# A change to a kernel

A Trainium2 kernel in raw Bass. Each change is traced through the code before it is run; then its result is given, and at the end why.

## The inputs

From the reference program:

~~~python
D_MODEL = 1024
BATCH = 1
SEQ = 512
DEPTH = 2
DEC_BATCH = 8
DEC_SEQ = 16
PAST_LEN = 512
CHUNK = 64
N_AB = (DEPTH + 1) // 2
N_ATT = DEPTH // 2
D_A = D_MODEL // 2
HEAD_A = 64
H_A = D_A // HEAD_A
DECAY_LORA = 64
AAA_LORA = 64
GATE_LORA = 128
A_COLS = 3 * D_A + DECAY_LORA + AAA_LORA + GATE_LORA
LNX_EPS = 64e-5
D_B = D_MODEL - D_A
GROUP_CH = 16
N_GROUPS = D_B // GROUP_CH
P_STATE = 64
AB_COLS = A_COLS + D_B
HEAD_DIM = 64
N_HEADS = D_MODEL // HEAD_DIM
N_KV = 4
GQ = N_HEADS // N_KV
WINDOW = 128
WIN_CHUNKS = WINDOW // CHUNK
WIN_BUF = min(WINDOW, PAST_LEN)
QKV_COLS = (N_HEADS + 2 * N_KV) * HEAD_DIM
SCALE = HEAD_DIM ** -0.5
D_FF = 4 * D_MODEL
RMS_EPS = 1e-6
kernel_name = 'hybrid_rwkv7_s5_swa_stream_step'
~~~

The reference program's inputs, by name, type and shape:

~~~text
x_prompt: float32 [1, 512, 1024]
x_sample: float32 [8, 16, 1024]
state_rwkv: float32 [1, 8, 8, 64, 64]
state_shift: float32 [1, 8, 1792]
state_ssm_re: float32 [1, 8, 32, 64]
state_ssm_im: float32 [1, 8, 32, 64]
cache_k: float32 [1, 8, 128, 4, 64]
cache_v: float32 [1, 8, 128, 4, 64]
norm_mix: float32 [2, 1024]
norm_ffn: float32 [2, 1024]
ab_w_in: float32 [1, 1024, 2304]
ab_mu: float32 [1, 1792]
rwkv_w0: float32 [1, 512]
rwkv_w2: float32 [1, 64, 512]
rwkv_a0: float32 [1, 512]
rwkv_a2: float32 [1, 64, 512]
rwkv_g2: float32 [1, 128, 512]
rwkv_k_k: float32 [1, 512]
rwkv_k_a: float32 [1, 512]
rwkv_r_k: float32 [1, 8, 64]
rwkv_lnx_w: float32 [1, 512]
rwkv_lnx_b: float32 [1, 512]
s5_lam_re: float32 [1, 32, 64]
s5_lam_im: float32 [1, 32, 64]
s5_log_dt: float32 [1, 32]
s5_b_re: float32 [1, 32, 64, 16]
s5_b_im: float32 [1, 32, 64, 16]
s5_c_re: float32 [1, 32, 16, 64]
s5_c_im: float32 [1, 32, 16, 64]
s5_d: float32 [1, 512]
s5_w_glu: float32 [1, 512, 512]
ab_w_out: float32 [1, 1024, 1024]
att_w_qkv: float32 [1, 1024, 1536]
att_q_norm: float32 [1, 64]
att_k_norm: float32 [1, 64]
att_sinks: float32 [1, 16]
att_w_out: float32 [1, 1024, 1024]
ffn_w1: float32 [2, 1024, 4096]
ffn_w2: float32 [2, 4096, 1024]
~~~

## The kernel

This version passes the check below. Parts that the changes do not touch are left out, as marked.

~~~python
from contextlib import ExitStack
import concourse.bass as bass
from concourse import mybir
F32 = mybir.dt.float32
F32R = mybir.dt.float32r
ALU = mybir.AluOpType
ACT = mybir.ActivationFunctionType
AX = mybir.AxisListType
P = 128
D = 1024
KT = D // P
NP_TOK, NB, ST = 512, 8, 16
T = NP_TOK + NB * ST
HALF = T // 2
# ... lines 15 to 39 left out
IN_TILES = [12, 13, 14, 15, 16, 17, 0, 1, 4, 5, 8, 9, 2, 3, 6, 7, 10, 11]
# ... lines 41 to 50 left out
C_L1, C_U1, C_LV = C_I64 + 64, C_I64 + 128, C_I64 + 192
C_ROW = C_LV + 5 * 64
# ... lines 53 to 56 left out
def hybrid_step(nc, xT, w, prm, cst, shift, w2a2, g2, wglu, bc5, h05, s0, ckT, cv, cko, cvo,
                y, o_shift, o_srw, o_prw, o_s5p, o_s5s, o_kv, o_ck, o_cv):
    with ExitStack() as ctx:
        def sb(name, shape, dt=F32, c=ctx):
            return c.enter_context(nc.sbuf_tensor(name, shape, dt))
        PS = ctx.enter_context(nc.psum_tensor("PS", [P, 8, 512], F32))
# ... lines 63 to 65 left out
        CS = sb("CS", [P, CST_COLS])
# ... lines 67 to 72 left out
        with ExitStack() as c0:
            GM = sb("GM", [P, 5 * 512], F32, c0)
            TT = sb("TT", [P, 5 * 256], F32, c0)
# ... lines 76 to 85 left out
        XHB, XLB = HH[:, 0:KT], HH[:, KT:2 * KT]
        with ExitStack() as c3:
            with ExitStack() as c10:
# ... lines 89 to 94 left out
                XM = sb("XM", [P, 5 * 128], F32, c10)
# ... lines 96 to 116 left out
            with ExitStack() as c5:
# ... lines 118 to 121 left out
                TP = sb("TP", [P, 5, T], F32, c5)
# ... lines 123 to 183 left out
        I64 = CS[:, C_I64:C_I64 + 64]
# ... lines 185 to 189 left out
        def half_mask(at):
            return CS[:, at:at + 64]
# ... lines 192 to 195 left out
        def sem(name):
            return ctx.enter_context(nc.semaphore(name))
# ... lines 198 to 234 left out
        lx_done, xm_ready, lt_done = sem("lx_done"), sem("xm_ready"), sem("lt_done")
        tt_first, tt_ready = sem("tt_first"), sem("tt_ready")
        au_done, au_ready, ro_done, o0_ready = (sem("au_done"), sem("au_ready"), sem("ro_done"),
                                                          sem("o0_ready"))
        um_ready, gh_done, gh_ready = sem("um_ready"), sem("gh_done"), sem("gh_ready")
        shifted, rate_ready, bo_ready = sem("shifted"), sem("rate_ready"), sem("bo_ready")
        gs_done, gs_ready, se_done, se_ready = sem("gs_done"), sem("gs_ready"), sem("se_done"), sem("se_ready")
        st_done, st_ready = sem("st_done"), sem("st_ready")
        oo_done, o_ready, ln_sum, ln_sq, ln_sd, ab_out = (sem("oo_done"), sem("o_ready"), sem("ln_sum"),
                                                          sem("ln_sq"), sem("ln_sd"), sem("ab_out"))
        qk_inv, qk_spread = sem("qk_inv"), sem("qk_spread")
        qk_sq, qk_sum, qk_rms, qk_ready = sem("qk_sq"), sem("qk_sum"), sem("qk_rms"), sem("qk_ready")
        v_pad, kd_ready, cache_in, vw_tr, vw_ready = (sem("v_pad"), sem("kd_ready"), sem("cache_in"), sem("vw_tr"),
                                                      sem("vw_ready"))
        qs_ready, ks_ready, ks_in = sem("qs_ready"), sem("ks_ready"), sem("ks_in")
        x_spilled = sem("x_spilled")
        sc_done, sm_sub, sm_exp, sm_p = sem("sc_done"), sem("sm_sub"), sem("sm_exp"), sem("sm_p")
        pt_tr, pt_ready, pv_done, o_hi, o_lo = sem("pt_tr"), sem("pt_ready"), sem("pv_done"), sem("o_hi"), sem("o_lo")
        stored = sem("stored")
        AO = N_IN + N_OUT + 4 * N_FF + N_QKV
        block = ctx.enter_context(nc.Block())
        def sequencer(eng, s):
            n = [0]
            def o(ins):
                n[0] += 1
                ins.then_inc(s, 1)
                eng.wait_ge(s, n[0])
            return o
        stages, at = {}, 0
        for name, n in (("in", N_IN), ("out", N_OUT), ("up00", N_FF), ("dn00", N_FF), ("up01", N_FF), ("dn01", N_FF),
                        ("qkv", N_QKV), ("ao", N_OUT), ("up10", N_FF), ("dn10", N_FF), ("up11", N_FF), ("dn11", N_FF)):
            stages[name] = (at, n)
            at += n
        assert at == SLOTS
        def unit0(name):
            return 2 * stages[name][0]
        def end_unit(name):
            return 2 * sum(stages[name])
        NORM_UNIT = {1: lambda k: unit0("out") + k + 1, 2: lambda k: unit0("dn01") + 2 * k + 2,
                     3: lambda k: unit0("ao") + k + 1}
        NORM_AT = {0: 0, 1: 2, 2: 3, 3: 4}
        GROUPS = [(0, 1), (2, 3), (4,)]
        BANK = [0, 2, 4]
        LEVELS = [5, 5, 3]
        LV_PAIR = sum(LEVELS)
        TOK_ORDER, TOK_BANK = [4, 0, 1, 2, 3], [4, 5, 4, 5, 4]
        NST = NCH - 1
        def place(t):
            return (t // 2, t % 2, 2) if t < 4 else (2, 0, 1)
        def gm_at(t, hh, a):
            g, i, n = place(t)
            return 1024 * g + 256 * (hh * n + i) + 64 * a
        def tt_at(t, a, hh):
            g, i, n = place(t)
            return 512 * g + 256 * i + 128 * a + 64 * hh
# ... lines 290 to 295 stand in the diff
        def group_banks(g, at):
            n = len(GROUPS[g])
            return PS[:, BANK[g]:BANK[g] + 2, at:at + 64 * n].rearrange("p c (i k) -> p i c k", k=64)
        def wa_bank(p, low):
            return 4 if p == 0 else 6
        LN_AT = 272
        def kk_at(p):
            return 0 if p == 0 else 256
        def kk_back_bank(p):
            return 4 if p == 0 else 6
        def bonus_bank(p):
            return 2 if p == 0 else 6
        def ln_bank(p):
            return 4 if p == NPAIR - 1 else 6
        def active(l):
            return [g for g in range(3) if LEVELS[g] > l]
        def lvn(p, l, g):
            return p * LV_PAIR + sum(len(active(m)) for m in range(l)) + active(l).index(g)
        @block.sync
        def _(sp):
            sp.dma_start(PR[:, :], prm).then_inc(params_in, 16)
            sp.dma_start(X[:, 0], xT[:, 0]).then_inc(x_in[0], 16)
            sp.dma_start(WR[:, 0], w[0]).then_inc(w_in[0], 16)
            for k in range(1, KT):
                sp.dma_start(X[:, k], xT[:, k]).then_inc(x_in[k], 16)
            sp.dma_start(CS[:, 0:2 * P], cst[:, 0:2 * P]).then_inc(ones_in, 16)
            sp.dma_start(WR[:, 1], w[1]).then_inc(w_in[1], 16)
            sp.dma_start(CS[:, 2 * P:C_RST], cst[:, 2 * P:C_RST]).then_inc(cst_in, 16)
            def load(i):
                for r in range(2):
                    sp.wait_ge(w_split, 4 * i + (2 * r - 2))
                    sp.dma_start(WR[:, r], w[bass.ds(2 * i + r, 1)].rearrange("a p c -> p (a c)")).then_inc(w_in[r], 16)
            def load_in(n):
                sp.wait_ge(w_split, 2 * n - 2)
                sp.dma_start(WR[:, n % 2], w[n]).then_inc(w_in[n % 2], 16)
            def toeplitz(j5):
                sp.wait_ge(gs5_evac, j5 + 1)
                sp.dma_start(GD[j5], GS5).then_inc(gd_out, 16)
                sp.wait_ge(gd_out, 16 * (j5 + 1))
                if j5 > 0:
                    sp.wait_ge(y5_done, j5)
                rows = GD[j5].rearrange("(g c) x -> c g x", c=16)
                for n in range(L5):
                    sp.dma_start(TOE[16 * (7 - n):16 * (8 - n), :, 16 * n:P], rows[:, :, 0:P - 16 * n]).then_inc(toe_in, 16)
            load_in(2)
            load_in(3)
            load_in(4)
            load_in(5)
            toeplitz(0)
            load_in(6)
            load_in(7)
# ... lines 347 to 375 left out
        @block.gpsimd
        def _(pool):
# ... lines 378 to 388 left out
            def mix(tile, dst):
# ... lines 390 to 393 left out
                o(gt(dst, dst, prm_col("mu", tile).broadcast_to((P, T)), M))
                gt(dst[:, 0:NP_TOK], dst[:, 0:NP_TOK], Z[:, tile, 1:1 + NP_TOK], A)
                return gt(ds_, ds_, zp[:, :, 1:1 + ST], A)
            def masked(a, src):
                four = (P, 4, 2, 64)
                return gt(TM3[:, a].rearrange("p b (h k) -> p b h k", h=2), src.unsqueeze(1).broadcast_to(four),
                          ROWM.unsqueeze(2).unsqueeze(3).broadcast_to(four), M).then_inc(um_ready, 1)
# ... lines 401 to 431 left out
        @block.tensor
        def _(pe):
# ... lines 434 to 446 left out
            def slot_as_ready(name, xh, xl, kt, wait, order, L=None):
# ... lines 448 to 456 left out
                for n, k in enumerate(order):
# ... lines 458 to 477 left out
            def slot(name, i, u, xh, xl, kt, first=None, between=None):
# ... lines 479 to 483 left out
                for j in range(2):
                    bank = first[j] if first else 2 * j
                    if name == "in" and i == 2:
                        pe.wait_ge(unit_evac, j + 1)
                    elif bank < 4:
                        pe.wait_ge(unit_evac, 2 * i + (2 * s0 + j - 1))
                    if bank == 4:
                        pe.wait_ge(rms_ready, 1)
                    for h in (range(2) if kt == KT else [j]):
                        out = PS[:, bank + (h if kt == KT else 0), 0:HALF]
# ... lines 494 to 570 left out
            def halves(bank, a, x):
                for h in range(2):
                    last = mm(PS[:, bank + h, 0:HALF], a, x[:, h * HALF:(h + 1) * HALF], start=True, stop=True)
# ... lines 574 to 593 left out
            for j5, at in enumerate(((10, 21), (13, 15), (15, 15), (17, 6))):
                for j in range(4):
                    S5_AT[at[0], at[1] + 9 * j] = (s5_y, j5, j)
            S5_AT[LORA_AT[0]], S5_AT[LORA_AT[1]] = (wa, 0, 0), (wa, 0, 1)
            def beside(i):
                def part(n):
                    at = (2 * i + (n - 1) // 48, (n - 1) % 48 + 1)
                    if at in S5_AT:
                        step, *what = S5_AT[at]
# ... lines 603 to 643 left out
                pe.wait_ge(bonus_in, p + 1)
                if p > 0:
                    pe.wait_ge(b_ready, p + 1)
                else:
                    pe.wait_ge(unit_evac, 2 * N_IN)
                if p > 0:
                    pe.wait_ge(*((glu_tanh, 2) if p == 1 else (ab_out, p - 1)))
                halves(bonus_bank(p), BD, BO[p % 3]).then_inc(bonus_sum, 1)
            QUADS = [(c, hh) for c in range(2) for hh in range(2)]
            def half(x):
                return slice(64 * x, 64 * x + 64)
            def chain(p, c):
                pe.wait_ge(st_ready, p * NCH + c)
                if c == 1:
                    pe.wait_ge(o0_ready, p + 1)
                for hh in range(2):
                    last = mm(PS[half(hh), 6, (c % 2) * CH:(c % 2 + 1) * CH], GH[half(hh), 0, c], SG[half(hh), c], start=True, stop=True)
                last.then_inc(st_done, 1)
            def outputs(p):
                pe.wait_ge(st_ready, (p + 1) * NCH)
                pe.wait_ge(se_ready, p + 1)
                if p + 1 < NPAIR:
                    pe.wait_ge(glu_tanh, 2 * p + 4)
                for c in range(NCH):
                    for hh in range(2):
                        mm(PS[half(hh), 6 + c // 5, (c % 5) * CH:(c % 5 + 1) * CH], SG[half(hh), c],
                           RT(p)[half(hh), c * CH:(c + 1) * CH], start=True, stop=True)
                for s in range(NB):
                    a = NP_TOK + s * ST
                    for hh in range(2):
                        last = mm(PS[half(hh), 7, a - HALF:a - HALF + ST], S0[half(hh), s], RT(p)[half(hh), a:a + ST],
                                  start=True, stop=True)
                last.then_inc(oo_done, 1)
            def by_token(p, i):
                t = TOK_ORDER[i]
                cols, b = slice(t * P, (t + 1) * P), TOK_BANK[i]
                if i >= 2:
                    pe.wait_ge(tok_ready, 5 * p + i - 1)
                tr(PS[:, b, 0:P], BETA[:, cols], IDN)
                tr(PS[:, b, P:2 * P], KAPPA(p)[:, cols], IDN)
                tr(PS[:, b, 2 * P:3 * P], RKV[:, 2, cols], IDN)
                tr(PS[:, b, 3 * P:4 * P], ARS[p % 2][:, t, 0], IDN).then_inc(tr_done, 1)
            def gram(p, g):
                n = len(GROUPS[g])
                for i, t in enumerate(GROUPS[g]):
                    for a, x in enumerate((BETA, KAPPA(p))):
                        for c, hh in QUADS:
                            at, tok = 256 * i + P * a, slice(t * P + 64 * c, t * P + 64 * c + 64)
                            last = mm(PS[half(c), BANK[g] + hh, at:at + P], x[half(hh), tok], ARS[p % 2][half(hh), t, :, half(c)],
                                      start=True, stop=True)
                last.then_inc(gram_done, 1)
            def first_level(p, g):
# ... lines 696 to 704 stand in the diff
                pe.wait_ge(tok_ready, 5 * p + 5)
                if p > 0:
                    pe.wait_ge(o_ready, p)
                else:
                    pe.wait_ge(g_out, 4)
                for t in range(5):
                    for hh in range(2):
                        at, gm = P * (t % 4) + 64 * hh, gm_at(t, hh, 2)
                        for c in range(2):
                            last = mm(PS[half(c), 6 + t // 4, at:at + 64], GM[half(c), gm:gm + 64], TOK[half(c), t, 2, half(hh)],
                                      start=True, stop=True)
                last.then_inc(u0_done, 1)
            def level_x(p, l):
                for g in active(l):
# ... lines 719 to 744 stand in the diff
                pe.wait_ge(u0_ready, p + 1)
                for i, t in enumerate(GROUPS[g]):
                    for hh in range(2):
                        at, t1 = 256 * i + P * hh, tt_at(t, 1, hh)
                        for c in range(2):
                            last = mm(PS[half(c), BANK[g], at:at + P], TT[half(c), t1:t1 + 64], TOK[half(c), t, 3:5, half(hh)],
                                      start=True, stop=True)
                last.then_inc(au_done, 1)
            def reads(p, g):
                for i, t in enumerate(GROUPS[g]):
                    for c, hh in QUADS:
                        br = gm_at(t, hh, 1)
                        mm(PS[half(hh), BANK[g] + c, 64 * i:64 * i + 64], AU[half(c), t, hh, 0], GM[half(c), br:br + 64],
                           start=True, stop=True)
            def tile_gh(p, g):
                pe.wait_ge(au_ready, 3 * p + g + 2)
                reads(p, g)
                for i, t in enumerate(GROUPS[g]):
                    at, ah = 256 + 64 * i, 384 + 64 * i
                    for c, hh in QUADS:
                        mm(PS[half(hh), BANK[g] + c, at:at + 64], AU[half(c), t, hh, 0], TOK[half(c), t, 0, half(hh)],
                           start=True, stop=True)
                    for c, hh in QUADS:
                        mm(PS[half(hh), BANK[g] + c, ah:ah + 64], TOK[half(c), t, 0, half(hh)], AU[half(c), t, hh, 1],
                           start=True, stop=False)
                    for c, hh in QUADS:
                        last = mm(PS[half(hh), BANK[g] + c, ah:ah + 64], TOK[half(c), t, 1, half(hh)], TOK[half(c), t, 2, half(hh)],
                                  start=False, stop=True)
                last.then_inc(gh_done, 1)
            def outputs_in(p):
                pe.wait_ge(*((bonus_ready, p + 2) if p + 1 < NPAIR else (ab_out, p)))
                for t in range(5):
                    for c, hh in QUADS:
                        br = gm_at(t, hh, 1)
                        mm(PS[half(hh), 6 + c, 64 * t:64 * t + 64], AU[half(c), t, hh, 1], GM[half(c), br:br + 64],
                           start=True, stop=False)
                    for c, hh in QUADS:
                        kr = gm_at(t, hh, 3)
                        last = mm(PS[half(hh), 6 + c, 64 * t:64 * t + 64], TOK[half(c), t, 2, half(hh)],
                                  GM[half(c), kr:kr + 64], start=False, stop=True)
                last.then_inc(ro_done, 1)
            def sample_g(p):
                pe.wait_ge(au_ready, 3 * p + 1)
                if p + 1 < NPAIR:
                    pe.wait_ge(kk_norm, p + 2)
                if p > 0:
                    pe.wait_ge(ln_sd, p)
                reads(p, 2)
                pe.wait_ge(um_ready, 3 * p + 1)
                for c, hh in QUADS:
# ... lines 795 to 931 left out
            def query_sums(p):
                pe.wait_ge(qk_sq, 2 * p + 4)
                for m in range(2):
                    for t in range(5):
                        at = 10 * m + 2 * t
                        last = mm(PS[:, 2, at:at + 2], SC[:, m, t * P:(t + 1) * P], BD[:, 0:P:64], start=True, stop=True)
# ... lines 938 to 1099 left out
        @block.scalar
        def _(act):
            o = sequencer(act, act_seq)
            fn = nc.scalar.activation
            def halves(bank):
                return PS[:, bank:bank + 2, 0:HALF]
            def h2(ap):
                return ap.rearrange("p (h t) -> p h t", h=2)
            def norm(L, n):
                xh = XHB if L == 0 else XH
                for k in range(KT):
# ... lines 1111 to 1117 left out
                    fn(xh[:, k], X[:, k], ACT.Copy, scale=prm_col("g", 8 * L + k)).then_inc(xn_hi, 1)
# ... lines 1119 to 1146 left out
            def transposed_powers(j5):
                for ri in range(2):
# ... lines 1149 to 1151 left out
                    fn(M1[:, ri].rearrange("p j c -> p (j c)"), PS[:, 4 + ri, :], ACT.Copy).then_inc(m1_ready, 1)
            def inputs_apart(j5):
# ... lines 1154 to 1156 left out
                for g in range(2):
                    q = slice(64 * g, 64 * g + 64)
                    last = fn(BBP[q, :, :, 16 * g:16 * g + 16], BB[q, :, 4 * j5:4 * j5 + 4], ACT.Copy)
                last.then_inc(bbp_ready, 1)
            def ends(j5):
# ... lines 1162 to 1165 left out
                fn(RHO[:, :, 1:NCP], S5[:, 10, 4 * j5:4 * j5 + 4].unsqueeze(2).broadcast_to((P, 4, NCP - 1)), ACT.Copy)
                for ri in range(2):
                    act.wait_ge(xs_done, 2 * j5 + ri + 1)
                    fn(XS[:, ri].rearrange("p j c -> p (j c)"), PS[:, 4 + ri, 0:4 * NC5], ACT.Copy).then_inc(xs_evac, 1)
# ... lines 1170 to 1184 left out
            def low_ranks():
# ... lines 1186 to 1188 left out
                fn(TL[:, 1], TL[:, 1], ACT.Copy, bias=0.5, scale=0.5).then_inc(lora_act, 1)
# ... lines 1190 to 1204 left out
                gelu_tanh(0)
                inputs_apart(2)
                u_in(3)
                transposed_powers(2)
                ends(2)
                gelu_square(1)
                gelu_tanh(1)
                transposed_powers(3)
                ends(3)
                inputs_apart(3)
                gelu_square(2)
                gelu_tanh(2)
                act.dma_start(W2[:, :], w2a2).then_inc(lora_w_in, 16)
                act.dma_start(RST, cst[:, C_RST:CST_COLS]).then_inc(rst_in, 16)
                act.wait_ge(hs_ready, 4)
                act.dma_start(o_s5p, HE[:, :, :]).then_inc(stored, 16)
                act.dma_start(o_s5s, HB[:, :, 2]).then_inc(stored, 16)
                low_ranks()
                squares(0)
                low_rank(0, 0)
                low_rank(0, 1)
                decays(0)
                kk_root(0)
                gelu_square(3)
                gelu_tanh(3)
                act.wait_ge(zl_ready, 1)
                act.dma_start(o_shift, ZL[:, :, :]).then_inc(stored, 16)
            def glu(j, h):
                act.wait_ge(glu_done, 2 * j + h + 1)
                fn(GO[j][:, h * HALF:(h + 1) * HALF], PS[:, 7, 0:HALF], ACT.Tanh, scale=0.25).then_inc(glu_tanh, 1)
            def squares(p):
                act.wait_ge(mixed, 2 * p + 2)
                if p == 0:
                    act.wait_ge(stored, 16 * 4)
                else:
                    act.wait_ge(feat_ready, p)
                fn(TP[:, 4], RKV[:, 1], ACT.Square, scale=prm_col("k_k", p)).then_inc(kk_sq, 1)
            def low_rank(p, low):
                act.wait_ge(wa_done, 2 * p + low + 1)
                fn(h2(TP[:, 2 + low]), halves(wa_bank(p, low)), ACT.Tanh, bias=HP[:, 4 * low + p:4 * low + p + 1],
                   scale=0.5).then_inc(wa_act, 1)
            def kk_root(p):
                act.wait_ge(kk_sum, p + 1)
                fn(KN[:, 0:10], PS[:, 5, kk_at(p):kk_at(p) + 10], ACT.Sqrt).then_inc(kk_norm, 1)
            def decays(p):
                act.wait_ge(cs_ready, p + 1)
                fn(TP[:, 0], TP[:, 0], ACT.Exp)
                o(fn(TP[:, 2], TP[:, 1], ACT.Exp))
                fn(TP[:, 1], TP[:, 1], ACT.Exp, scale=-1.0).then_inc(decay_exp, 1)
            def level_t(p, l):
# ... lines 1255 to 1265 stand in the diff
                fn(TOK[:, 4, 4], PS[:, 7, 0:P], ACT.Copy).then_inc(u0_ready, 1)
            def tile_au(p, at, g):
                t0, n = GROUPS[g][0], len(GROUPS[g])
                act.wait_ge(au_done, 3 * p + at + 1)
                fn(AU[:, t0:t0 + n].rearrange("p i h a k -> p (i h a k)"), PS[:, BANK[g], 0:256 * n],
                   ACT.Copy).then_inc(au_ready, 1)
            def tile_o0(p):
                act.wait_ge(ro_done, p + 1)
                fn(O0.rearrange("p (i c k) -> p i c k", c=2, k=64), PS[:, 6:8, 0:HALF].rearrange("p c (i k) -> p i c k", k=64),
                   ACT.Copy).then_inc(o0_ready, 1)
            def finish_center(p):
                act.wait_ge(ln_sum, 3 * p + 1)
                fn(h2(LC(p)), halves(ln_bank(p)), ACT.Copy)
                fn(h2(LO(p)), halves(ln_bank(p)), ACT.Square).then_inc(ln_sq, 1)
            def rate_in(p):
                act.wait_ge(wa_act, 2 * p + 1)
                fn(TP[:, 0], TP[:, 2], ACT.Copy, bias=-0.5 * EXPM05, scale=-0.5 * EXPM05).then_inc(rate_ready, 1)
            def bonus_bias(p):
                act.wait_ge(bonus_ready, p + 1)
                fn(BO[p % 3], BO[p % 3], ACT.Identity, bias=prm_col("lnb", p)).then_inc(bo_ready, 1)
            def mix_shift(tile, dst):
                ds_ = dst[:, NP_TOK:T].rearrange("p (b t) -> p b t", b=NB)
                zp = Z[:, tile, 1 + NP_TOK:ZW].rearrange("p (b t) -> p b t", b=NB)
                fn(dst[:, 0:NP_TOK], Z[:, tile, 0:NP_TOK], ACT.Copy, scale=prm_col("mu", tile))
                fn(ds_, zp[:, :, 0:ST], ACT.Copy, scale=prm_col("mu", tile)).then_inc(shifted, 1)
            def next_keys(p):
                act.wait_ge(bk_ready, 2 * p)
                mix_shift(4 + p, RKV[:, 1])
            def next_reads(p):
                act.wait_ge(feat_ready, p)
                mix_shift(p, RKV[:, 0])
            def next_values(p):
                act.wait_ge(tr_done, 5 * p)
                act.wait_ge(bonus_ready, p)
                mix_shift(8 + p, RKV[:, 2])
            def finish_sd(p):
                act.wait_ge(ln_sum, 3 * p + 2)
                fn(KN[:, 10:20], PS[:, 5, LN_AT:LN_AT + 10], ACT.Sqrt, bias=prm_col("eps_ln"), scale=1.0 / 64).then_inc(ln_sd, 1)
            def state_out(p):
                act.wait_ge(st_ready, (p + 1) * NCH)
                act.dma_start(o_prw[p], SG[:, NCH]).then_inc(prw_stored, 16)
            def tiles(p):
                nxt, prev = p + 1 < NPAIR, p > 0
                if p == 0:
                    act.wait_ge(y5_done, 4)
                    act.dma_start(G2[:, :], g2).then_inc(g2_in, 16)
                for i, t in enumerate(TOK_ORDER):
                    act.wait_ge(tr_done, 5 * p + i + 1)
                    fn(TOK[:, t, 0:4].rearrange("p a c -> p (a c)"), PS[:, TOK_BANK[i], :], ACT.Copy).then_inc(tok_ready, 1)
                    if nxt and i == 1:
# ... lines 1316 to 1371 left out
            def ab_high(k):
                if k < 4:
                    act.wait_ge(ab_out, k + 1)
                    fn(XHB[:, k], Z[:, k, 0:T], ACT.Copy).then_inc(xn_hi, 1)
                else:
                    act.wait_ge(glu_out, k - 3)
                    fn(prompt_cols(XHB[:, k]), GO5[k - 4][:, :, 0:NCP], ACT.Copy, scale=0.25)
                    for h in range(2):
                        last = fn(sample_cols(XHB[:, k], h), GO5[k - 4][:, :, NCP + h * NB:NCP + (h + 1) * NB], ACT.Copy,
# ... lines 1381 to 1407 left out
            def value_rows(lo, hi):
                for n in range(lo, hi):
                    act.wait_ge(vw_tr, n + 1)
                    if n < NCH:
                        fn(VW[:, n], PS[:, 4 + n % 4, 0:256], ACT.Copy).then_inc(vw_ready, 1)
                    else:
                        fn(VS[CH:KEYS, n - NCH], PS[0:ST, 4 + n % 4, 0:256], ACT.Copy).then_inc(vw_ready, 1)
# ... lines 1415 to 1427 left out
            def transposed(i):
# ... lines 1429 to 1434 left out
                fn(PT[0:kk, g:g + 4].rearrange("p g q -> p (g q)"), PS[0:kk, 6, :], ACT.Copy).then_inc(pt_ready, 1)
            def out_high(i):
                act.wait_ge(pv_done, i + 1)
                ps, dst = o_tiles(i, XHB)
                fn(dst, ps, ACT.Copy).then_inc(o_hi, 1)
# ... lines 1440 to 1503 left out
        @block.vector
        def _(dve):
# ... lines 1506 to 1511 left out
            def halves(bank):
                return PS[:, bank:bank + 2, 0:HALF]
# ... lines 1514 to 1523 left out
            def evac_in(u):
                dve.wait_ge(unit_done, u + 1)
                tile, bank = IN_TILES[u], {2: 6, 3: 4}.get(u, 2 * (u % 2))
                ps, c0 = [PS[:, bank, 0:HALF], PS[:, bank + 1, 0:HALF]], NP_TOK - HALF
                if tile < A_TILES:
                    tt(Z[:, tile, 1:1 + HALF], ps[0], RSTD[:, 0:HALF], M)
                    tt(Z[:, tile, 1 + HALF:1 + NP_TOK], ps[1][:, 0:c0], RSTD[:, HALF:NP_TOK], M)
                    zs = Z[:, tile, 1 + NP_TOK:ZW].rearrange("p (b t) -> p b t", b=NB)
                    last = tt(zs[:, :, 1:1 + ST], ps[1][:, c0:HALF].rearrange("p (b t) -> p b t", b=NB),
                              RSTD[:, NP_TOK:T].rearrange("p (b t) -> p b t", b=NB), M)
                else:
                    uf, c5 = UF[:, tile - A_TILES], HALF // L5
                    tt(uf[:, :, 0:c5], ps[0].rearrange("p (c t) -> p t c", t=L5),
                       RSTD[:, 0:HALF].rearrange("p (c t) -> p t c", t=L5), M)
                    tt(uf[:, :, c5:NCP], ps[1][:, 0:c0].rearrange("p (c t) -> p t c", t=L5),
                       RSTD[:, HALF:NP_TOK].rearrange("p (c t) -> p t c", t=L5), M)
                    us, rs = [x.rearrange("p (b h t) -> p h t b", h=2, t=L5) for x in (ps[1][:, c0:HALF], RSTD[:, NP_TOK:T])]
# ... lines 1541 to 1572 left out
            def s5_scalars():
# ... lines 1574 to 1591 left out
                for k in (1, 2, 4):
                    a = [PW[:, ri, :, 1:k + 1] for ri in range(2)]
                    b = [PW[:, ri, :, k:k + 1].broadcast_to((P, NPR5, k)) for ri in range(2)]
                    cmul([(PW[:, 0, :, k + 1:2 * k + 1], PW[:, 1, :, k + 1:2 * k + 1], ident)], a, b, tmps((NPR5, k)))
                    yield
            def s5_inputs():
# ... lines 1598 to 1614 left out
                coef = [s[13].unsqueeze(2).broadcast_to((P, NPR5, 16)), s[14].unsqueeze(2).broadcast_to((P, NPR5, 16))]
# ... lines 1616 to 1618 left out
            def s5_turns():
# ... lines 1620 to 1627 left out
                for k in (1, 2, 4, 8, 16, 32):
                    n = min(k, NCP - 1 - k)
                    b = [ET[:, ri, :, k:k + 1].broadcast_to((P, NPR5, n)) for ri in range(2)]
# ... lines 1631 to 1633 left out
            def s5_powers(j5):
# ... lines 1635 to 1638 left out
                a = [PW[:, ri, pr, 0:L5].unsqueeze(3).broadcast_to(shape) for ri in range(2)]
                b = [BB[:, ri, pr].unsqueeze(2).broadcast_to(shape) for ri in range(2)]
# ... lines 1641 to 1649 left out
            def s5_outs(j5):
                pr = slice(4 * j5, 4 * j5 + 4)
                shape = (P, 4, L5 + 1, 16)
                a = [PW[:, ri, pr].unsqueeze(3).broadcast_to(shape) for ri in range(2)]
                b = [BC[:, 2 + ri, pr].unsqueeze(2).broadcast_to(shape) for ri in range(2)]
# ... lines 1655 to 1671 left out
            def s5_samples(j5):
                pr = slice(4 * j5, 4 * j5 + 4)
                two = (P, 2, 4, NB)
                p8 = [PW[:, ri, pr, L5:L5 + 1].unsqueeze(1).broadcast_to(two) for ri in range(2)]
# ... lines 1676 to 1686 left out
            def s5_states(j5):
# ... lines 1688 to 1690 left out
                e = [ET[:, ri, pr].unsqueeze(1).broadcast_to(both) for ri in range(2)]
# ... lines 1692 to 1770 left out
            def kk_inverse(p):
# ... lines 1772 to 1774 left out
                v.tensor_copy(TP[:, 4].rearrange("p (a c) -> p a c", c=64),
                              KN[:, 0:10].unsqueeze(2).broadcast_to((P, 10, 64))).then_inc(kk_inv, 1)
            def kk_scale(p):
                T4, T5, bank = TP[:, 3], TP[:, 4], kk_back_bank(p)
                dve.wait_ge(kk_spread, p + 1)
                o(tt(T5, PS[:, bank:bank + 2, :].rearrange("p a c -> p (a c)")[:, 0:T], KAPPA(p), M))
# ... lines 1781 to 1803 left out
            def finish_3(p):
                dve.wait_ge(ln_sd, p + 1)
                o(v.reciprocal(KN[:, 10:20], KN[:, 10:20]))
                v.tensor_copy(LS.rearrange("p (a c) -> p a c", c=64),
                              KN[:, 10:20].unsqueeze(2).broadcast_to((P, 10, 64))).then_inc(ln_inv, 1)
# ... lines 1809 to 1861 left out
                s5_states(1)
                evac_in(11)
                s5_powers(3)
                evac_in(12)
                s5_outs(2)
                s5_kernel(2)
                gelu_arg(1)
                evac_in(13)
                s5_states(2)
                evac_in(14)
                gelu_out(1)
                s5_outs(3)
                s5_kernel(3)
                s5_states(3)
                evac_in(15)
                gelu_arg(2)
                gelu_out(2)
                mix_first()
                dve.wait_ge(unit_evac, 2 * N_IN - 2)
                last_columns(0, 10)
                decay_sums(0)
                evac_in(16)
                rates(0)
                bonus_terms(0)
                evac_in(17)
                dve.wait_ge(unit_evac, 2 * N_IN)
                last_columns(10, A_TILES)
                kk_inverse(0)
                kk_scale(0)
                beta_kappa(0)
                reads_in(0)
                bonus(0)
                gelu_arg(3)
                gelu_out(3)
            def tile_gm(p, g):
                n = len(GROUPS[g])
                dve.wait_ge(gram_done, 3 * p + g + 1)
                mask = cstt(C_PS if g < 2 else C_SS)
                dst = GM[:, 1024 * g:1024 * g + 512 * n]
                if n == 2:
                    shape = (P, 8, P)
                    src = PS[:, BANK[g]:BANK[g] + 2, :].rearrange("p h (a c) -> p (h a) c", c=P)
                    dst, mask = dst.rearrange("p (a c) -> p a c", c=P), mask.unsqueeze(1).broadcast_to(shape)
                else:
                    shape = (P, 2, 2, P)
                    src = PS[:, BANK[g]:BANK[g] + 2, 0:256].rearrange("p h (a c) -> p h a c", c=P)
                    dst = dst.rearrange("p (h a c) -> p h a c", h=2, c=P)
                    mask = mask.unsqueeze(1).unsqueeze(1).broadcast_to(shape)
                o(tt(dst, src, mask, M))
                ba = GM[:, 1024 * g:1024 * g + 512 * n].rearrange("p (h i a k) -> p h i a k", h=2, a=4, k=64)[:, :, :, 0]
                tt(ba, ba, I64.unsqueeze(1).unsqueeze(1).broadcast_to((P, 2, n, 64)), A).then_inc(gm_ready, 1)
# ... lines 1913 to 1931 stand in the diff
                          ARS[p % 2][:, t0:t0 + n, 1].rearrange("p i (c k) -> p i c k", c=2), A)
            def tile_gh(p, g):
                ch, n = 4 * g, len(GROUPS[g])
                four = (P, n, 2, 64)
                dve.wait_ge(gh_done, 2 * p + g + 1)
                gh, gg = [GH[:, a, ch:ch + 4].rearrange("p (i c) k -> p i c k", c=2) for a in (1, 0)]
                pend = PEND[:, p % 2, ch:ch + 4].rearrange("p (i c) -> p i c", c=2).unsqueeze(3).broadcast_to(four)
                last = tt(gh, group_banks(g, 384), pend, M)
                if g == 0:
                    o(last)
                    v.tensor_copy(SG[:, 1], GH[:, 1, 0]).then_inc(st_ready, 1)
                tt(gg, group_banks(g, 256), I64.unsqueeze(1).unsqueeze(1).broadcast_to(four), A)
                tile_rt(p, g).then_inc(gh_ready, 1)
            def sample_rt(p):
                dve.wait_ge(gs_done, 2 * p + 1)
                tile_rt(p, 2)
                tt(GS[:, 0].rearrange("p (c b) k -> p c b k", c=2), PS[:, 4:6, 256:512].rearrange("p c (b k) -> p c b k", b=4),
                   I64.unsqueeze(1).unsqueeze(1).broadcast_to((P, 2, 4, 64)), A).then_inc(gs_ready, 1)
            def sample_hs(p):
                dve.wait_ge(gs_done, 2 * p + 2)
                four = (P, 2, 4, 64)
                pend = PEND[:, p % 2, NCH:NCH + NB].rearrange("p (c b) -> p c b", c=2).unsqueeze(3).broadcast_to(four)
                tt(GS[:, 1].rearrange("p (c b) k -> p c b k", c=2),
                   PS[:, 4:6, 0:256].rearrange("p c (b k) -> p c b k", b=4), pend, M).then_inc(gs_ready, 1)
            def sample_state(p):
                dve.wait_ge(se_done, p + 1)
                if p > 0:
                    dve.wait_ge(srw_stored, 16 * p)
                pend = PEND[:, p % 2, NCH:NCH + NB].unsqueeze(2).broadcast_to((P, NB, 64))
                o(tt(SRO[:, :, :], PS[:, 5, :].rearrange("p (b k) -> p b k", b=NB), pend, M))
                tt(SRO[:, :, :], SRO[:, :, :], GS[:, 1], A).then_inc(se_ready, 1)
            def chain(p, c):
                dve.wait_ge(st_done, p * NST + c)
                stt(SG[:, c + 1], PS[:, 6, (c % 2) * CH:(c % 2 + 1) * CH], PEND[:, p % 2, c:c + 1], GH[:, 1, c], M, A).then_inc(st_ready, 1)
            def front(p):
                def steps(*cs):
                    for c in cs:
                        if p > 0:
                            chain(p - 1, c)
                steps(1, 2)
                tile_gm(p, 0)
                steps(3, 4)
                tile_gm(p, 1)
                steps(5, 6, 7)
                tile_gm(p, 2)
                tile_first(p, 0)
                if p > 0:
                    finish_1(p - 1)
                tile_first(p, 1)
                tile_first(p, 2)
# ... lines 1982 to 2100 left out
            def spread_in(p):
# ... lines 2102 to 2104 left out
                tt(SPL.rearrange("p (a h c) -> p a h c", a=2, h=2),
                   RQ[:, p].rearrange("p (a t h) -> p a t h", a=2, h=2)[:, :, 4].unsqueeze(3).broadcast_to((P, 2, 2, 64)),
                   prm_cols("qrow").unsqueeze(1).unsqueeze(1).broadcast_to((P, 2, 2, 64)), M).then_inc(qk_inv, 1)
# ... lines 2108 to 2134 left out
            def unit_views(i):
                kv, kk = i // KV_UNITS, P if i % KV_UNITS < 4 else KEYS
                sink = (SK[:, 4 * kv:4 * kv + 4].rearrange("p (a b) -> p a b", a=2) if kk == P
                        else SK[:, 16 + 2 * kv:18 + 2 * kv].unsqueeze(2).broadcast_to((P, 2, 2)))
                ps = PS[:, 4:6, 0:2 * kk].rearrange("p h (a k) -> p h a k", a=2)
                sm = [SM[:, i % 2, a, 0:4].rearrange("p (h a) -> p h a", h=2) for a in range(6)]
                e = ee(i)[:, 0:4 * kk].rearrange("p (h a k) -> p h a k", h=2, a=2)
                return ps, sink, sm, e, (P, 2, 2, kk)
            def less_max(i):
                kv, t = i // KV_UNITS, i % KV_UNITS
                ps, sink, sm, e, shape = unit_views(i)
# ... lines 2146 to 2151 left out
                o(v.tensor_reduce(sm[0], ps, AX.X, ALU.max))
# ... lines 2153 to 2157 left out
            def over_sum(i):
                ps, sink, sm, e, shape = unit_views(i)
# ... lines 2160 to 2162 left out
                tt(e, e, sm[5].unsqueeze(3).broadcast_to(shape), M).then_inc(sm_p, 1)
            def out_low(i):
                dve.wait_ge(o_hi, i + 1)
                ps, dst = o_tiles(i, XLB)
                _, hi = o_tiles(i, XHB)
                tt(dst, ps, hi.bitcast(F32), S_).then_inc(o_lo, 1)
# ... lines 2169 to 2239 left out
def constants():
    import numpy as np
    r, c = np.arange(P)[:, None], np.arange(P)[None, :]
    tiles = [r == c, r >= 0 * c, r // 64 == c // 64]
    r, c = r % 64, c[:, 0:64]
    for ch in (CH, ST):
        same = r // ch == c // ch
# ... lines 2247 to 2256 left out
    tiles.append(np.broadcast_to(np.where(t < NP_TOK, t % CH, t % ST) != 0, (P, T)))
    return np.concatenate(tiles, axis=1).astype(np.float32)
def cols(a):
    return a.reshape(-1, P).T
def kernel(**inputs):
# ... lines 2262 to 2294 left out
    parts += [const(1e-6), const(64e-6), const(64e-5), const(np.pi / 2), cols(x["s5_d"][0]), pairs(x["s5_lam_re"][0]), pairs(x["s5_lam_im"][0]),
              pairs(np.broadcast_to(x["s5_log_dt"][0][:, None], (32, 64)))]
    parts += [np.broadcast_to(sinks.transpose(0, 2, 1).reshape(1, 16), (P, 16)),
              np.broadcast_to(sinks.transpose(1, 0, 2)[None, :, None], (4, 2, ST, 4, 2)).reshape(P, 8),
              np.broadcast_to(x["att_q_norm"][0].reshape(1, 64), (P, 64))]
# ... lines 2300 to 2317 left out
    args += [nc.dram_tensor(f"out_{i}", s, F32, kind="ExternalOutput").ap() for i, s in enumerate(SHAPES)]
# ... lines 2319 to 2336 left out
~~~

## The check

Each version is built for the chip and then run in the instruction-level simulator with its race detector on. The run must end, and the outputs must be finite and agree with the reference within bounds. A version can fail by a data race, a semaphore race, a deadlock, NaN or inf, wrong values, a read of memory that it has not written, or a refusal by the build. The simulator fills memory that was never written with NaN and refuses most reads of bytes that still belong to an earlier tile.

## Change 1, to the kernel above

~~~diff
--- before.py
+++ after.py
@@ -290,6 +290,8 @@
         def xm_at(t, hh):
             g, i, n = place(t)
             return 256 * g + 128 * i + 64 * hh
+        def turned(t, hh, l, c):
+            return c ^ hh if l < LEVELS[place(t)[0]] else c
         def group_tokens(ap2d, g):
             t0, n = GROUPS[g][0], len(GROUPS[g])
             return ap2d[:, t0 * P:(t0 + n) * P].rearrange("p (i c k) -> p i c k", c=2, k=64)
@@ -696,9 +698,13 @@
                 pe.wait_ge(gm_ready, 3 * p + g + 1)
                 for i, t in enumerate(GROUPS[g]):
                     for hh in range(2):
-                        gm = gm_at(t, hh, 0)
+                        at, gm = P * i + 64 * hh, gm_at(t, hh, 0)
                         for c in range(2):
-                            last = mm(PS[half(c), BANK[g] + hh, 64 * i:64 * i + 64], GM[half(c), gm:gm + 64], I64[half(c)],
+                            mm(PS[half(c), BANK[g], at:at + 64], GM[half(c), gm:gm + 64], I64[half(c)], start=True, stop=True)
+                    for hh in range(2):
+                        at, gm = 256 + 64 * i, gm_at(t, hh, 0)
+                        for c in range(2):
+                            last = mm(PS[half(turned(t, hh, 0, c)), BANK[g] + hh, at:at + 64], I64[half(c)], GM[half(c), gm:gm + 64],
                                       start=True, stop=True)
                 last.then_inc(lv_done, 1)
             def values_in(p):
@@ -719,26 +725,29 @@
                     pe.wait_ge(*((tt_first, 3 * p + g + 1) if l == 0 else (tt_ready, lvn(p, l - 1, g) + 1)))
                     for i, t in enumerate(GROUPS[g]):
                         for hh in range(2):
-                            at, gm, t0 = P * i + 64 * hh, gm_at(t, hh, 0), tt_at(t, 0, hh)
+                            at, gm, t0 = 64 * i, gm_at(t, hh, 0), tt_at(t, 0, hh)
                             for c in range(2):
-                                last = mm(PS[half(c), BANK[g], at:at + 64], GM[half(c), gm:gm + 64], TT[half(c), t0:t0 + 64],
-                                          start=True, stop=True)
+                                last = mm(PS[half(turned(t, hh, l, c)), BANK[g] + hh, at:at + 64], GM[half(c), gm:gm + 64],
+                                          TT[half(c), t0:t0 + 64], start=True, stop=True)
                     last.then_inc(lx_done, 1)
             def level_t(p, l):
                 for g in active(l):
                     pe.wait_ge(xm_ready, lvn(p, l, g) + 1)
+                    final = l + 1 == LEVELS[g]
                     for i, t in enumerate(GROUPS[g]):
+                        if not final:
+                            for hh in range(2):
+                                at, xm, t1 = 64 * i, xm_at(t, hh), tt_at(t, 1, hh)
+                                for c in range(2):
+                                    r = half(turned(t, hh, l, c))
+                                    mm(PS[half(c), BANK[g] + hh, at:at + 64], TT[r, t1:t1 + 64], XM[r, xm:xm + 64],
+                                       start=True, stop=True)
                         for hh in range(2):
                             xm, t1 = xm_at(t, hh), tt_at(t, 1, hh)
-                            if l + 1 < LEVELS[g]:
-                                at = 256 * i + 64 * hh
-                                for c in range(2):
-                                    mm(PS[half(c), BANK[g] + 1, at:at + 64], TT[half(c), t1:t1 + 64], XM[half(c), xm:xm + 64],
-                                       start=True, stop=True)
-                            at = 256 * i + P + 64 * hh
+                            bank, at = (BANK[g] + hh, 256 + 64 * i) if final else (BANK[g], 256 + P * i + 64 * hh)
                             for c in range(2):
-                                last = mm(PS[half(c), BANK[g] + 1, at:at + 64], XM[half(c), xm:xm + 64], TT[half(c), t1:t1 + 64],
-                                          start=True, stop=True)
+                                r, q = half(turned(t, hh, l, c)), half(turned(t, hh, l + 1, c))
+                                last = mm(PS[q, bank, at:at + 64], XM[r, xm:xm + 64], TT[r, t1:t1 + 64], start=True, stop=True)
                     last.then_inc(lt_done, 1)
             def tile_au(p, g):
                 pe.wait_ge(tt_ready, lvn(p, LEVELS[g] - 1, g) + 1)
@@ -1255,11 +1264,13 @@
                 for g in active(l):
                     n = len(GROUPS[g])
                     act.wait_ge(lt_done, lvn(p, l, g) + 1)
-                    tf, ps = TT[:, 512 * g:512 * g + 256 * n], PS[:, BANK[g] + 1, 0:256 * n]
-                    if l + 1 == LEVELS[g]:
-                        tf = tf.rearrange("p (i a k) -> p i a k", a=2, k=P)[:, :, 1]
-                        ps = ps.rearrange("p (i a k) -> p i a k", a=2, k=P)[:, :, 1]
-                    fn(tf, ps, ACT.Copy).then_inc(tt_ready, 1)
+                    tv = TT[:, 512 * g:512 * g + 256 * n].rearrange("p (i a h k) -> p a i h k", a=2, h=2, k=64)
+                    if l + 1 < LEVELS[g]:
+                        fn(tv[:, 0], PS[:, BANK[g]:BANK[g] + 2, 0:64 * n].rearrange("p h (i k) -> p i h k", k=64), ACT.Copy)
+                        ps = PS[:, BANK[g], 256:256 + P * n].rearrange("p (i h k) -> p i h k", h=2, k=64)
+                    else:
+                        ps = PS[:, BANK[g]:BANK[g] + 2, 256:256 + 64 * n].rearrange("p h (i k) -> p i h k", k=64)
+                    fn(tv[:, 1], ps, ACT.Copy).then_inc(tt_ready, 1)
             def tile_u0(p):
                 act.wait_ge(u0_done, p + 1)
                 fn(TOK[:, 0:4, 4], PS[:, 6, :].rearrange("p (i k) -> p i k", i=4), ACT.Copy)
@@ -1913,19 +1924,19 @@
             def tile_first(p, g):
                 n = len(GROUPS[g])
                 dve.wait_ge(lv_done, 3 * p + g + 1)
-                tv = TT[:, 512 * g:512 * g + 256 * n].rearrange("p (i a h k) -> p h i a k", a=2, h=2, k=64)
-                ba = GM[:, 1024 * g:1024 * g + 512 * n].rearrange("p (h i a k) -> p h i a k", h=2, a=4, k=64)
-                ps = PS[:, BANK[g]:BANK[g] + 2, 0:64 * n].rearrange("p h (i k) -> p h i k", k=64)
-                four = (P, 2, n, 64)
-                tt(tv[:, :, :, 1], ba[:, :, :, 0], half_mask(C_U1).unsqueeze(1).unsqueeze(1).broadcast_to(four), M)
-                tt(tv[:, :, :, 0], ps, half_mask(C_L1).unsqueeze(1).unsqueeze(1).broadcast_to(four), M).then_inc(tt_first, 1)
+                tv = TT[:, 512 * g:512 * g + 256 * n].rearrange("p (i a h k) -> p a i h k", a=2, h=2, k=64)
+                three = (P, n, 2, 64)
+                tt(tv[:, 0], PS[:, BANK[g], 0:P * n].rearrange("p (i h k) -> p i h k", h=2, k=64),
+                   half_mask(C_L1).unsqueeze(1).unsqueeze(1).broadcast_to(three), M)
+                tt(tv[:, 1], PS[:, BANK[g]:BANK[g] + 2, 256:256 + 64 * n].rearrange("p h (i k) -> p i h k", k=64),
+                   half_mask(C_U1).unsqueeze(1).unsqueeze(1).broadcast_to(three), M).then_inc(tt_first, 1)
             def level_x(p, l):
                 for g in active(l):
                     n = len(GROUPS[g])
                     dve.wait_ge(lx_done, lvn(p, l, g) + 1)
-                    tt(XM[:, 256 * g:256 * g + P * n].rearrange("p (a k) -> p a k", k=64),
-                       PS[:, BANK[g], 0:P * n].rearrange("p (a k) -> p a k", k=64),
-                       half_mask(C_LV + 64 * l).unsqueeze(1).broadcast_to((P, 2 * n, 64)), M).then_inc(xm_ready, 1)
+                    tt(XM[:, 256 * g:256 * g + P * n].rearrange("p (i h k) -> p i h k", h=2, k=64),
+                       PS[:, BANK[g]:BANK[g] + 2, 0:64 * n].rearrange("p h (i k) -> p i h k", k=64),
+                       half_mask(C_LV + 64 * l).unsqueeze(1).unsqueeze(1).broadcast_to((P, n, 2, 64)), M).then_inc(xm_ready, 1)
             def tile_rt(p, g):
                 t0, n = GROUPS[g][0], len(GROUPS[g])
                 return tt(group_tokens(RT(p), g), group_banks(g, 0),
~~~

### Trace

1. Hunks in order.
- `turned`: new helper, giving `c ^ hh` for `l` below the group's `LEVELS` and `c` once `l` equals it.
- PE `first_level`: the transposes move to bank `BANK[g]`, columns `P*i+64*hh`. New identity copies of GM go to `BANK[g]+hh`, columns `256+64*i`, on half `turned`.
- PE `level_x`: output goes to `BANK[g]+hh`, columns `64*i`, half turned.
- PE `level_t`: the T0 product goes to `BANK[g]+hh`, columns `64*i`. T1 goes to `BANK[g]` from column 256, or at the final level to `BANK[g]+hh` from column 256.
- ACT `level_t`: two copies at non-final levels, one at the final level; `tt_ready` is still incremented once.
- DVE `tile_first`: both inputs now come from PSUM. DVE `level_x` reads two banks.
- No semaphore is added or removed.

2. Do operand partitions agree, and does the half swap close? Take t=1, hh=1, g=0, l=0, c=0.
- `first_level` writes the copy from rows `half(0)` to `half(1)`, bank 1, columns 320:384. `tile_first` therefore leaves T1 of c=0 in TT rows 64:128, and T0 in rows 0:64.
- `level_x` uses `GM[half(0)]` and `TT[half(0), t0]`, equal rows, and writes X to half 1, bank 1, columns 64:128. XM of c=0 is then in half 1.
- `level_t` has `r = half(1)`. `TT[r,t1]` and `XM[r,xm]` hold the same c, and the T0 result returns to `half(0)`. T1 goes to q = half(turned at l=1) = half 1.
- At l=4, `turned(t,hh,5,c)` is c, so q is half 0 and T1 comes home.
- `tile_au` reads `TT[half(c), t1]` with `TOK[half(c)]` after the final level, so the home position is the right one. For g=2 the final level is l=2 and `turned(4,hh,3,c)` is c, likewise.
The algebra is unchanged.

3. Is the identity copy the old value? `I64^T @ GM` gives GM. The old code masked GM directly with `C_U1`, and the new code masks the PSUM copy. The body of `mm` is left out, but the old transpose also passed GM through `mm` against I64, so T0 already carried whatever rounding that has. `r, c = r % 64, c[:, 0:64]` makes later masks formed from r equal on both halves. The lines that form the LV masks are partly left out. On this printed line a turned block gets the same mask.

4. Could two row tiles write one bank and quadrant together? The Trainium skill's PSUM page says that different row tiles of one tiling mode on one bank × quadrant collide.
- `first_level`: in bank `BANK[g]`, rows c go only to half c, from the transposes and from the hh=0 copies. In bank `BANK[g]+1`, rows c go only to half 1-c.
- `level_x`: hh=0 is c to c in the first bank, hh=1 is c to 1-c in the second.
- `level_t` T0: hh=1 is rows 1-c to half c, second bank, the same crossing. Non-final T1 is r to r in the first bank. Final T1 with hh=1 is rows 1-c to half c in the second bank.
Each bank × quadrant therefore keeps one row tile through the whole sequence. The `+ hh` in the bank index closes it.

5. Column overlap within a group, n=2.
- First bank: the transposes take 0:256 and the hh=0 copies 256:384.
- Second bank: the hh=1 copies take 256:384.
- X takes 0:128 of both banks. T0 then takes 0:128 again, and non-final T1 takes 256:512 of the first bank.
- T0 overwrites X only after `pe.wait_ge(xm_ready, lvn(p, l, g) + 1)`, when DVE has read X.
- The next X overwrites T0 only after `tt_ready`.
Every product has `start=True, stop=True`, so no open sum can lose its bits. Nothing overlaps while live.

6. Semaphores. `last` in `first_level` is the final hh=1, c=1 copy, and matmuls complete in program order on PE, so `lv_done` covers the transposes as well. `lx_done` and `lt_done` are one per group and level as before. In ACT `level_t` only the second copy increments. ACT is a strict FIFO, and the second copy is the later instruction, so PE's wait follows both reads. In l=0, g=0, p=0, `lvn` is 0: DVE waits for 1, ACT for 1, and the next `level_x` for 1. The last trip, l=4, has active groups 0 and 1 only and counts stay 13 per pair, matching `LV_PAIR`.

7. Operand legality and shapes. `tv` as `p a i h k` indexed by a is [128, n, 2, 64], with strides 256, 64 and 1. The PSUM view `p h (i k) -> p i h k` has the same shape. Each DVE instruction takes one PSUM input, with the mask in SBUF. The fp32 outputs go to SBUF. Ranks equal those of `tile_o0` and of the old `tile_first`. `xm_at = 256g + 128i + 64hh` agrees with the `(i h k)` write. At n=1 the slices are 0:64, 0:128, 256:384 and 256:320, all inside 512.

8. Does anything else live in the newly used columns? For g=2, bank 5 used only columns 0:256 during levels. Now the hh=1 copy and the final T1 write 256:320 there. `kk_at(p)` is 256 for p>0, and `LN_AT = 272`, both in bank 5 and read by ACT in `kk_root` and `finish_sd`. Could the sums be live when the final T1 of l=2 is written? That would be a lost sum or an unordered overwrite. The PE placement of those sums is in the left-out lines.

9. Evidence from printed lines.
- `sample_g` waits `au_ready, 3*p+1`, then `kk_norm, p+2` and `ln_sd, p`, before rewriting banks 4 and 5. Those two waits would add nothing if ACT had run `kk_root` and `finish_sd` before `tile_au` of group 2, since ACT runs in order. They fit sums placed after group 2's three levels, during l=3 and 4.
- In the old code an ACT read of bank 5 lying between group 2's levels would already have faced PE's `level_t` writes to bank 5, and bank conflicts ignore columns. That also points to a placement after l=2.
- Against it, the start at 256 looks chosen to avoid 0:256.
- At the first level, LN of p-1 need not yet be in bank 5 if its squares follow `finish_1(p - 1)`. DVE issues that after `tile_first(p, 0)`, which leaves group 2's copy on PE free to come earlier.
This stays open, leaning safe.

10. Other users of second banks. Bank 5 is now written by `level_x` too, between `tt_ready` and `xm_ready`. DVE reads it only after `lx_done`, and ACT's preceding read precedes `tt_ready`. Banks 1 and 3 have the same order. `tile_au` writes `BANK[g]` only after the final `tt_ready`, so the final copies from both banks are finished. WAR on TT and XM is covered by `lt_done`, and by `lx_done` coming after the earlier `level_t` on PE.

11. Weighing. The half swap returns home at each group's last level, row tiles stay apart by bank, and waits cover every reused region in the printed code. The riskiest new access is bank 5, 256:320, in the final level of group 2, beside the kk and LN sums. The nearest printed closure is `pe.wait_ge(kk_norm, p + 2)` with `pe.wait_ge(ln_sd, p)` in `sample_g`, which suggests that the sums come after that level. If they did not, an overwrite reported as a race, or wrong values, would follow. The forecast is a pass, with that reservation.

Verdict before the run: it passes the check (chance of passing: 66 in 100).

### Result

The version passed the check. It also gave the right result on a Trainium2 chip.

## Why change 1 passed

A near version failed with a data race:

~~~text
PsumBankConflict: PSUM bank conflict (core 0): PE WRITE(PS) and the earlier PE WRITE(PS) both use PSUM bank 0, partitions 64-95, and nothing orders them: the earlier instruction is PE instruction #1176 and engine PE is only synchronized with PE instructions through #1158. PSUM collision: two Tensor Engine matmuls from different row tiles (stationary operands at SBUF partitions 64 and 0, tiling mode 64x64) write the same PSUM bank quadrant (partitions 64-127 and 64-127) without ordering. The PE array runs different row tiles of one tiling mode concurrently; on trn2 this is NRT error 1004 (PSUM_COLLISION) at 4 or more fp32 columns per matmul and silently wrong sums at 1-2 columns.
[cut]
~~~

From that version to this one (the hunks that bear on the fault; 2 others are left out):

~~~diff
--- before.py
+++ after.py
@@ -292,7 +292,5 @@
             return 256 * g + 128 * i + 64 * hh
         def turned(t, hh, l, c):
-            g, i, n = place(t)
-            swap = {0: 0, 1: 1, 2: l % 2, 3: (l + 1) % 2}[2 * i + hh] if l < LEVELS[g] else 0
-            return c ^ swap
+            return c ^ hh if l < LEVELS[place(t)[0]] else c
         def group_tokens(ap2d, g):
             t0, n = GROUPS[g][0], len(GROUPS[g])
@@ -699,14 +697,14 @@
             def first_level(p, g):
                 pe.wait_ge(gm_ready, 3 * p + g + 1)
-                for a in range(2):
-                    for i, t in enumerate(GROUPS[g]):
-                        for hh in range(2):
-                            at, gm = 256 * i + P * a + 64 * hh, gm_at(t, hh, 0)
-                            for c in range(2):
-                                block, one = GM[half(c), gm:gm + 64], I64[half(c)]
-                                if a == 0:
-                                    mm(PS[half(c), BANK[g], at:at + 64], block, one, start=True, stop=True)
-                                else:
-                                    last = mm(PS[half(turned(t, hh, 0, c)), BANK[g], at:at + 64], one, block, start=True, stop=True)
+                for i, t in enumerate(GROUPS[g]):
+                    for hh in range(2):
+                        at, gm = P * i + 64 * hh, gm_at(t, hh, 0)
+                        for c in range(2):
+                            mm(PS[half(c), BANK[g], at:at + 64], GM[half(c), gm:gm + 64], I64[half(c)], start=True, stop=True)
+                    for hh in range(2):
+                        at, gm = 256 + 64 * i, gm_at(t, hh, 0)
+                        for c in range(2):
+                            last = mm(PS[half(turned(t, hh, 0, c)), BANK[g] + hh, at:at + 64], I64[half(c)], GM[half(c), gm:gm + 64],
+                                      start=True, stop=True)
                 last.then_inc(lv_done, 1)
             def values_in(p):
@@ -728,7 +726,7 @@
                     for i, t in enumerate(GROUPS[g]):
                         for hh in range(2):
-                            at, gm, t0 = P * i + 64 * hh, gm_at(t, hh, 0), tt_at(t, 0, hh)
+                            at, gm, t0 = 64 * i, gm_at(t, hh, 0), tt_at(t, 0, hh)
                             for c in range(2):
-                                last = mm(PS[half(turned(t, hh, l, c)), BANK[g], at:at + 64], GM[half(c), gm:gm + 64],
+                                last = mm(PS[half(turned(t, hh, l, c)), BANK[g] + hh, at:at + 64], GM[half(c), gm:gm + 64],
                                           TT[half(c), t0:t0 + 64], start=True, stop=True)
                     last.then_inc(lx_done, 1)
@@ -736,12 +734,19 @@
                 for g in active(l):
                     pe.wait_ge(xm_ready, lvn(p, l, g) + 1)
-                    lanes = [(i, t, hh, c) for i, t in enumerate(GROUPS[g]) for hh in range(2) for c in range(2)]
-                    for i, t, hh, c in lanes if l + 1 < LEVELS[g] else []:
-                        at, xm, t1, v = 256 * i + 64 * hh, xm_at(t, hh), tt_at(t, 1, hh), half(turned(t, hh, l, c))
-                        mm(PS[half(c), BANK[g] + 1, at:at + 64], TT[v, t1:t1 + 64], XM[v, xm:xm + 64], start=True, stop=True)
-                    for i, t, hh, c in sorted(lanes, key=lambda x: (x[2], x[0])):
-                        at, xm, t1, v = 256 * i + P + 64 * hh, xm_at(t, hh), tt_at(t, 1, hh), half(turned(t, hh, l, c))
-                        last = mm(PS[half(turned(t, hh, l + 1, c)), BANK[g] + 1, at:at + 64], XM[v, xm:xm + 64], TT[v, t1:t1 + 64],
-                                  start=True, stop=True)
+                    final = l + 1 == LEVELS[g]
+                    for i, t in enumerate(GROUPS[g]):
+                        if not final:
+                            for hh in range(2):
+                                at, xm, t1 = 64 * i, xm_at(t, hh), tt_at(t, 1, hh)
+                                for c in range(2):
+                                    r = half(turned(t, hh, l, c))
+                                    mm(PS[half(c), BANK[g] + hh, at:at + 64], TT[r, t1:t1 + 64], XM[r, xm:xm + 64],
+                                       start=True, stop=True)
+                        for hh in range(2):
+                            xm, t1 = xm_at(t, hh), tt_at(t, 1, hh)
+                            bank, at = (BANK[g] + hh, 256 + 64 * i) if final else (BANK[g], 256 + P * i + 64 * hh)
+                            for c in range(2):
+                                r, q = half(turned(t, hh, l, c)), half(turned(t, hh, l + 1, c))
+                                last = mm(PS[q, bank, at:at + 64], XM[r, xm:xm + 64], TT[r, t1:t1 + 64], start=True, stop=True)
                     last.then_inc(lt_done, 1)
             def tile_au(p, g):
~~~

The easiest break is on PE. `turned` sends an hh=1 block from stationary rows c to output half 1-c, while hh=0 stays c to c. By the Trainium skill's PSUM page, and by the message, different row tiles of one tiling mode must not write one bank × quadrant unordered.

What keeps this right is the `+ hh` in `BANK[g] + hh`. The first bank takes only rows c to half c, the second only the crossed rows. Non-final T1 goes to `BANK[g]` with r equal to q. Final T1, which turns back to `half(c)`, goes to `BANK[g] + hh`.

The near version put straight and crossed blocks together in `BANK[g]`, in `first_level` and `level_x`, and in `BANK[g] + 1` in `level_t`. The message names bank 0, stationary partitions 64 and 0, both writing 64-127. Likely it is `first_level` with g=0: a straight transpose or copy with c=1 (row 64 to half 1), and a crossed copy with hh=1, c=0 (row 0 to half 1). `level_x` has the same pattern; the message does not name the lines.

The swap changes no sum: T0 returns to `half(c)` at every level, T1 at the last one, which `tile_au` reads.

The trace in hindsight. Step 4 decided it: the `+ hh` keeps one row tile in each bank × quadrant, which is exactly what the near version lacks. The counts recompute: columns 320:384 for t=1, 13 level counts per pair, and 256:320 overlapping the sums at 256 and 272. Steps 8 and 9 rested on left-out lines, a guess about where PE places the kk and LN sums in bank 5. The pass settles that doubt for the simulated program: neither a race nor wrong values appeared there. Step 3 left part of the LV masks and the body of `mm` unseen; the passing values settle that too.

To carry over. When a change moves matmul outputs to another partition half, list stationary row half, output half and bank for every matmul of one tiling mode up to a wait or an explicit drain that covers the earlier ones, and check that each bank × quadrant receives only one row tile.
